# A change to a kernel

A Trainium2 kernel in raw Bass. Each change is traced through the code before it is run; then its result is given, and at the end why.

## The inputs

From the reference program:

~~~python
D_MODEL = 1024
BATCH = 1
SEQ = 512
DEPTH = 2
CHUNK = 64
N_MIXERS = 2
RWKV_HEAD = 64
RWKV_HEADS = D_MODEL // RWKV_HEAD
DECAY_LORA = 64
AAA_LORA = 64
MV_LORA = 32
GATE_LORA = 160
GN_EPS = 64e-5
CONV_WIDTH = 31
FFN_CONV_WIDTH = 3
D_FF = 2816
MEM_TOKENS = 256
XATTN_HEADS = 4
XATTN_HEAD_DIM = D_MODEL // XATTN_HEADS
NORM_EPS = 1e-6
LN_EPS = 1e-5
DEPTH_2 = 1
Q_BLOCK = 128
GLA_HEADS = 4
GLA_DK = 64
GLA_DV = 128
GLA_LOWRANK = 16
GLA_TAU = 16.0
FOX_HEADS = 8
FOX_HD = 64
CONV_W = 3
EPS = 1e-6
GLA_WIDTH = GLA_HEADS * GLA_DV
FOX_WIDTH = FOX_HEADS * FOX_HD
IN_SPLITS = (GLA_HEADS * GLA_DK, GLA_HEADS * GLA_DK, GLA_WIDTH, GLA_WIDTH, GLA_LOWRANK,
             FOX_WIDTH, FOX_WIDTH, FOX_WIDTH, FOX_HEADS, D_MODEL, D_MODEL)
IN_COLS = sum(IN_SPLITS)
IN_OFFSETS = tuple(int(v) for v in np.cumsum(IN_SPLITS)[:-1])
_drawn_inputs = setup_inputs
def setup_inputs(seed=0):
    out = dict(first_inputs(seed))
    for name, value in second_inputs(seed + 1).items():
        if name != "x":
            out[name + "_2"] = value
    return out
def setup_inputs(seed=0):
    import zlib
    import numpy as np
    out = dict(_drawn_inputs(seed))
    spreads = {}
    factors = {'mem_norm_g': 4.211,
     'norm_xattn_g': 6.365,
     'rwkv_w1': 2.908,
     'rwkv_w2': 2.832,
     'rwkv_ln_b': 3.326,
     'conv_b_in': 4.234,
     'conv_ln_b': 4.352,
     'conv_b_out': 2.736,
     'norm_mix_g_2': 3.566,
     'gla_alpha_b_2': 3.462,
     'gla_out_norm_g_2': 8.0,
     'fox_q_norm_g_2': 8.0,
     'fox_k_norm_g_2': 8.0,
     'gate_b_2': 3.801,
     'norm_ffn_g_2': 12.033,
     'conv_b_2': 16.646,
     'norm_final_g_2': 7.821}
    for name, (base, spread) in spreads.items():
        noise = np.random.default_rng([zlib.crc32(name.encode()), seed]).standard_normal(out[name].shape)
        drawn = base * np.exp(spread * noise) if base else spread * noise
        out[name] = __import__('jax').numpy.asarray(drawn.astype(out[name].dtype))
    for name, factor in factors.items():
        out[name] = (out[name] * factor).astype(out[name].dtype)
    return out
~~~

## The kernel

This version passes the check below. Parts that the changes do not touch are left out, as marked.

~~~python
from contextlib import ExitStack
import numpy as np
import concourse.bass as bass
from concourse import mybir
F32 = mybir.dt.float32
F32R = mybir.dt.float32r
ALU = mybir.AluOpType
ACT = mybir.ActivationFunctionType
AX = mybir.AxisListType
P = 128
D = 1024
KT = D // P
T = 512
MEM = 256
# ... lines 15 to 17 left out
SLOTS = 4
CH = 64
NCH = T // CH
CONVW = 31
HALF = 256
# ... lines 23 to 36 left out
UNIT0 = {}
_u = 0
for _name, _n in STREAM:
    UNIT0[_name] = _u
# ... lines 41 to 60 left out
def constants():
# ... lines 62 to 82 left out
    centre = f((s + 64) % P == t) - f((s // 64) != (t // 64)) / 64
# ... lines 84 to 97 left out
class Chain:
    def __init__(self, eng, sem):
        self.eng, self.sem, self.base, self.n, self.at = eng, sem, 0, 0, None
    def step(self, ins):
        ins.then_inc(self.sem, 1)
        self.n += 1
    def wait(self, back=0):
        v = self.base + self.n - back
        self.eng.wait_ge(self.sem, v if self.at is None else self.at + v)
    def enter(self, i, stride):
        self.base, self.n, self.at = self.base + self.n, 0, i * stride
    def leave(self, rounds, stride):
        assert self.n == stride, (self.n, stride)
        self.base, self.n, self.at = self.base + stride * rounds, 0, None
# ... lines 112 to 118 left out
    def norm(self, stage, split=True):
        n = KT if split else 0
        self.take(stage, sq=KT, rstd=1, split=n, val=n)
    def __call__(self, stage, what):
        return self.first[stage, what]
def build_program(nc, dram):
    plan = Plan()
# ... lines 126 to 132 left out
        plan.take(stage, tile=n)
# ... lines 134 to 172 left out
    with ctx:
# ... lines 174 to 176 left out
        def at(name, shape, dtype, offset):
            assert offset + size(shape) <= nc.sbuf_usable_end, (name, offset)
            return nc.alloc_sbuf_tensor_at(name, shape, dtype, offset=offset)
# ... lines 180 to 183 left out
        def sem(name):
            return ctx.enter_context(nc.semaphore(name))
# ... lines 186 to 191 left out
        acth = place("acth", [P, KT, T], F32R)
        actl = place("actl", [P, KT, T], F32R)
# ... lines 194 to 198 left out
        tmp = place("tmp", [P, 2, T])
        sq_at = cursor[0]
        sq = place("sq", [P, 2, T])
        rstd_at = cursor[0]
        rstd = place("rstd", [P, T])
        zone = cursor[0]
        ident, ones, blk64 = (common[:, j * P:(j + 1) * P] for j in range(3))
        b_eps, b_ln, b_gn, b_rn, b_q, b_eps2 = (eps[:, j:j + 1] for j in range(6))
# ... lines 207 to 209 left out
        def pc(name, k=0):
            c = k + PCOL[name]
            return par[:, c:c + 1] if isinstance(c, int) else par[:, bass.ds(c, 1)]
        cursor[0] = zone
        seqs = place("seqs", [P, 5, 16, 4, CH])
        seq = {n: seqs[:, j] for j, n in enumerate("wakrv")}
        v_at = cursor[0] - 16384
        yx_at = cursor[0]
        mixl = {0: place("mixl", [P, KT, T], F32R), 1: actl, 2: at("mixl_a", [P, KT, T], F32R, zone + 16384)}
        mixh = {0: at("mixh", [P, KT, T], F32R, v_at), 1: acth, 2: at("mixh_w", [P, KT, T], F32R, zone)}
        MIX_TO = {"k": 1, "w": 2, "r": 0, "a": 2, "g": 2, "v": 1}
        bsel = at("bsel", [P, 4, P], F32, rstd_at)
        gmidh = place("gmidh", [P, 2, T], F32R)
        gmidl = place("gmidl", [P, 2, T], F32R)
        mid_at = cursor[0]
        bonus = place("bonus", [8, 2, T])
        midh, midl = at("midh", [P, T], F32R, mid_at), at("midl", [P, T], F32R, mid_at + 2048)
        mid_all, gmid_all = at("mid_all", [P, T], F32, mid_at + 2048), at("gmid_all", [P, 2, T], F32, mid_at - 4096)
        plast = place("plast", [P, 16, 4])
        selk = place("selk", [P, 4, 8])
        kk, cs = (at("prep_" + n, [P, 4, T], F32, xt_at + 8192 * j) for j, n in enumerate(("kk", "cs")))
# ... lines 231 to 233 left out
        room = [[act_at, act_at + 32768], [yx_at, yx_at + 16384], [xt_at, xt_at + 16384], [tmp_at, tmp_at + 10240]]
        def core(name, shape):
            r = next(r for r in room if r[0] + size(shape) <= r[1])
            r[0] += size(shape)
            return at("core_" + name, shape, F32, r[0] - size(shape))
        def both(name, *shape):
            return [core(f"{name}{g}", [P, *shape, CH]) for g in range(2)]
        c_core = place("c_core", [P, 7, CH])
        m_n16, m_a, m_be, ident64 = c_core[:, 0, :], c_core[:, 1:4, :], c_core[:, 4:6, :], c_core[:, 6, :]
        ND, AN0, CC, AT, TF, XX, UU, SS, VS = (both(n, 4) for n in ("nd", "an", "cc", "at", "tf", "x", "u", "s", "vs"))
# ... lines 244 to 252 stand in the diff
        vtok = place("vtok", [P, 2, D])
        delta1 = place("delta1", [P, 2, T])
        smax, snegm, ssum, srec = (place("soft_" + n, [P, 4, 4]) for n in ("max", "negm", "sum", "rec"))
        cursor[0] = zone + 32768
        mem = place("mem", [P, KT, MEM])
        memh = place("memh", [P, KT, MEM], F32R)
        query = place("query", [P, KT, T])
        prob = place("prob", [P, 2, 4, MEM])
        probt = place("probt", [P, 2, 2, T])
        assert cursor[0] == yx_at
        cursor[0] = yx_at + 2048
# ... lines 264 to 266 left out
        headl = at("headl", [P, KT, T], F32R, zone + 32768)
        cursor[0] = zone
# ... lines 269 to 272 left out
        delta2 = at("delta2", [P, 2, T], F32, cu_at)
        acc_y, acc_x = (at("acc_" + n, [P, T], F32, cu_at + 8256 + 2048 * j) for j, n in enumerate("yx"))
        cursor[0] = zone + 49152
# ... lines 276 to 313 left out
        bank = [psum[:, i, :] for i in range(8)]
# ... lines 315 to 318 left out
        def key_square(j):
            return sq[:, j, :] if j < 2 else tmp[:, j - 2, :] if j < 4 else kk[:, j - 4, :]
        raw_in = [sem(f"raw_in{i}") for i in range(SLOTS)]
        x_in = [sem(f"x_in{j}") for j in range(4)]
        par_in, common_in, selk_in, ccore_in, cpost_in, xagain_in = (
            sem(n) for n in ("par_in", "common_in", "selk_in", "ccore_in", "cpost_in", "xagain_in"))
        split_hi = sem("split_hi")
        split_done = sem("split_done")
        units_used = sem("units_used")
        tile_full = sem("tile_full")
        evacuated = sem("evacuated")
# ... lines 330 to 332 left out
        val_ready, hi_ready, lo_ready = sem("val_ready"), sem("hi_ready"), sem("lo_ready")
        mid_split = sem("mid_split")
        x_ready = sem("x_ready")
        sum_mm, acc_ready = sem("sum_mm"), sem("acc_ready")
        dve_chain, act_chain = sem("dve_chain"), sem("act_chain")
        bsel_in, kss_ready, rn_ready, bsel_mm, kk_ready = (
            sem(n) for n in ("bsel_in", "kss_ready", "rn_ready", "bsel_mm", "kk_ready"))
        scan_ready, decay_ready = sem("scan_ready"), sem("decay_ready")
# ... lines 341 to 348 stand in the diff
        vt_mm, vt_ready = sem("vt_mm"), sem("vt_ready")
        sc_mm, smax_ready, p_exp, p_ready = sem("sc_mm"), sem("smax_ready"), sem("p_exp"), sem("p_ready")
        pt_mm, pt_v, pt_a = sem("pt_mm"), sem("pt_v"), sem("pt_a")
        conv_ready, gate_ready = sem("conv_ready"), sem("gate_ready")
        diag_ready, tap_mm, tap_ready = sem("diag_ready"), sem("tap_mm"), sem("tap_ready")
        pad_ready, sig_ready, glu_ready, u_ready, mean_mm, uc_ready = (
# ... lines 355 to 365 left out
        UC = SLOTS
        SC = 2
        def numbered(names, per=1, first=()):
            done = list(first) + [(what, c + ahead) for c in range(-1, NCH) for what, ahead in names
                                  if 0 <= c + ahead < NCH and (what, c + ahead) != ("S", NCH - 1)]
            return {step: per * (n + 1) for n, step in enumerate(done)}
        IN_AT = numbered((("M2", 1), ("M4", 1), ("M8", 1), ("T4", 1), ("S", 0), ("AM", 1), ("T32", 1), ("KM", 1)), 2)
        X_AT = numbered((("X", 0), ("U", 0), ("N", 2), ("Y", 0), ("TT", 1), ("T32", 1), ("Z", 1), ("T64", 1)), 2, [("N", 0)])
        ACT_AT = numbered((("M2", 1), ("X", 0), ("M4", 1), ("U", 0), ("M8", 1), ("Y", 0), ("TT", 1), ("AM", 1),
                           ("Z", 1), ("KM", 1), ("AN", 2)), 1, [("AN", 0)])
        DVE_AT = numbered((("M4", 1), ("M8", 1), ("T4", 1), ("S", 0), ("CC", 1), ("N", 2), ("T32", 1), ("BE", 1), ("T64", 1)),
# ... lines 377 to 387 left out
        def _(sp):
            for j in range(4):
                sp.dma_start(xt[:, 2 * j:2 * j + 2, 1:T + 1], dram["x"][:, 2 * j:2 * j + 2, :]).then_inc(x_in[j], 16)
            sp.dma_start(common[:, :], dram["c_common"]).then_inc(common_in, 16)
            sp.dma_start(par[:, :], dram["par"]).then_inc(par_in, 16)
            with sp.Fori(0, UNITS // SLOTS) as i:
                for s in range(SLOTS):
                    sp.wait_ge(split_done, i * SLOTS + s + 1)
                    sp.dma_start(raw[:, s, :], dram["weights"][i * SLOTS + s]).then_inc(raw_in[s], 16)
        @block.gpsimd
        def _(pool):
# ... lines 399 to 421 left out
            pool.sem_inc(split_done, UC)
# ... lines 423 to 437 left out
        def _(pe):
            pe.sem_inc(units_used, UC)
            pe.sem_inc(sq_used, SC)
            pe.sem_inc(bonus_mm, SC)
            def product(out, slot, b, hi, lo, start, stop, rows=slice(0, P)):
                w_h, w_l = wh[rows, slot, b * P:(b + 1) * P], wl[rows, slot, b * P:(b + 1) * P]
                for w, m, first, last in ((w_h, hi, start, False), (w_h, lo, False, False), (w_l, hi, False, stop)):
                    for n in range(0, out.shape[1], HALF):
                        ins = pe.matmul(out[:, n:n + HALF], w, m[:, n:n + HALF], start=first and n == 0,
                                        stop=last and n + HALF >= out.shape[1])
                return ins
# ... lines 449 to 454 left out
            def dense(stage, source, hi, lo, n=T, units=None, skip=0, also=None):
                u0, t0 = UNIT0[stage] + skip, plan(stage, "tile") + skip
# ... lines 457 to 480 left out
            def down(stage, source, hi, lo):
                u0, t0 = UNIT0[stage], plan(stage, "tile")
# ... lines 483 to 519 left out
            u, t0, f0 = UNIT0["w2a2"], plan("w2a2", "tile"), plan("w2a2", "full")
# ... lines 521 to 628 left out
            def core_round(i, c, n):
# ... lines 630 to 667 left out
                for g in range(2):
                    if n:
                        pe.wait_ge(core_a[g], when(ACT_AT, "M4", i, 1))
                        pe.wait_ge(core_v[g], when(DVE_AT, "M4", i, 1))
# ... lines 672 to 680 left out
                for g in range(2):
                    if n:
                        pe.wait_ge(core_a[g], when(ACT_AT, "M8", i, 1))
                        pe.wait_ge(core_v[g], when(DVE_AT, "M8", i, 1))
# ... lines 685 to 699 left out
                for g in range(2):
                    if c:
                        pe.wait_ge(core_a[g], when(ACT_AT, "Y", i, 0))
                        pe.wait_ge(core_v[g], when(DVE_AT, "S", i, 0))
                    else:
                        pe.wait_ge(core_v[g], when(DVE_AT, "T4", i, 1))
# ... lines 706 to 710 left out
                def keys_free(g):
                    if n > 1:
                        pe.wait_ge(core_v[g], when(DVE_AT, "N", i, 2))
                    else:
                        pe.wait_ge(core_v[g], when(DVE_AT, "CC", i, 1))
# ... lines 716 to 727 left out
                pe.wait_ge(core_v[0], when(DVE_AT, "T32", i, 1))
# ... lines 729 to 734 left out
                pe.wait_ge(core_v[1], when(DVE_AT, "T32", i, 1))
# ... lines 736 to 753 left out
            for g in range(2):
                for q in range(4):
                    core_n(g, q, lambda q: seq["a"][:, 8 * g, q, :], lambda q: seq["w"][:, 8 * g, q, :])
            core_round(-1, 0, 2)
            with pe.Fori(0, NCH - 2) as i:
                core_round(i, 2, 2)
            core_round(NCH - 2, 2, 1)
            core_round(NCH - 1, 2, 0)
# ... lines 762 to 794 stand in the diff
            def values_by_token(l):
                for mt in range(2):
                    for c in range(2):
                        for j in range(4):
                            ins = pe.transpose(bank[4 + 2 * mt + c][:, j * P:(j + 1) * P],
                                               vals[:, 4 * c + j, mt * P:(mt + 1) * P], ident)
                        ins.then_inc(vt_mm, 1)
# ... lines 802 to 808 left out
            def attention(l):
# ... lines 810 to 816 left out
                if l == 0:
                    dense("q0", "norm_x0", acth, actl, units=4)
# ... lines 819 to 821 left out
                    dense("q0", "norm_x0", acth, actl, units=4, skip=4)
# ... lines 823 to 834 left out
                for h in range(4):
# ... lines 836 to 850 left out
                    for dt in range(2):
# ... lines 852 to 856 left out
                        ins.then_inc(tile_full, 1)
# ... lines 858 to 903 left out
            def hybrid():
# ... lines 905 to 1045 left out
                u0, t0 = UNIT0["branch"], plan("branch", "tile")
# ... lines 1047 to 1070 left out
        def _(act):
# ... lines 1072 to 1075 left out
            def weight_high(u, i=None, per=SLOTS):
                if isinstance(i, int):
                    u, i = u + i * per, None
                    if u >= UNITS:
                        return
                s = u % SLOTS
                if i is None:
                    act.wait_ge(units_used, u + 1)
                    act.wait_ge(raw_in[s], 16 * (u // SLOTS) + 16)
                else:
                    act.wait_ge(units_used, i * per + (u + 1))
                    act.wait_ge(raw_in[s], i * (16 * (per // SLOTS)) + (16 * (u // SLOTS) + 16))
                    hold()
                act.activation(wh[:, s, :], raw[:, s, :], ACT.Identity).then_inc(split_hi, 1)
# ... lines 1090 to 1119 left out
            def high_part(stage, to, n=T, count=KT):
                g0, v0 = plan(stage, "split"), plan(stage, "val")
# ... lines 1122 to 1127 left out
            def bank_of(t):
                return bank[t % 4]
            def used(stage, j=0):
                act.wait_ge(units_used, UNIT0[stage] + j + 1 + UC)
            def seq_tile(stage, i, name, j):
                used(stage, i)
                act.activation(seq[name][:, 8 * (j // 4):8 * (j // 4) + 8, j % 4, :],
                               bank_of(plan(stage, "tile") + i).rearrange("p (c t) -> p c t", t=CH),
                               ACT.Identity).then_inc(evacuated, 1)
                weight_high(UNIT0[stage] + i + SLOTS)
# ... lines 1138 to 1142 left out
            def deltas(stage, buf, per, bias=None, skip=0, count=8):
                t0, x0 = plan(stage, "tile"), plan(stage, "x") + skip
                with act.Fori(0, count // 4) as i:
                    for s in range(4):
# ... lines 1147 to 1149 left out
                        act.activation(buf[:, s % 2, :], bank_of(t0 + s)[:, :], ACT.Identity,
                                       bias=bias(i * 4 + s) if bias else 0.0).then_inc(evacuated, 1)
                        weight_high(UNIT0[stage] + skip + s + SLOTS, i)
            def deltas_normed(stage, buf, per, norm, gain=None, split=True, bias=None, h=acth):
                t0, x0, sq0 = plan(stage, "tile"), plan(stage, "x"), plan(norm, "sq")
                g0, v0 = (plan(norm, "split"), plan(norm, "val")) if split else (0, 0)
                n = 2 if gain else 1
                def four(i):
                    for s in range(4):
# ... lines 1159 to 1163 left out
                        act.activation(buf[:, s % 2, :], bank_of(t0 + s)[:, :], ACT.Identity,
                                       bias=bias(i * 4 + s) if bias else 0.0).then_inc(evacuated, 1)
                        weight_high(UNIT0[stage] + (s + 1) * per - 1 + SLOTS, i, 4 * per)
                        act.wait_ge(x_ready, i * 4 + (x0 + s + 1 + SC))
                        for j in range(n):
                            act.wait_ge(sq_used, i * (4 * n) + (sq0 + n * s + j + 1))
                            hold()
                            act.activation(sq[:, (n * s + j) % 2, :], x(i * 4 + s), ACT.Square,
                                           scale=pc(gain, i * 4 + s) if j else 1.0).then_inc(sq_ready, 1)
# ... lines 1173 to 1238 left out
            t0, f0 = plan("w2a2", "tile"), plan("w2a2", "full")
            for j in range(KT):
                act.wait_ge(tile_full, f0 + 2 * j + 2)
                for h, (to, bias) in enumerate((("w", "w0"), ("a", "a0"))):
                    act.activation(seq[to][:, 8 * (j // 4):8 * (j // 4) + 8, j % 4, :],
                                   bank_of(t0 + 2 * j + h).rearrange("p (c t) -> p c t", t=CH),
                                   ACT.Sigmoid, bias=pc(bias, j)).then_inc(evacuated, 1)
# ... lines 1246 to 1248 left out
            for j in range(KT):
                act.activation(key_square(j).rearrange("p (c t) -> p c t", t=CH), tile_of("k", j), ACT.Square,
                               scale=pc("k_k", j)).then_inc(sq_ready, 1)
# ... lines 1252 to 1254 left out
            chain.wait()
            act.activation(bonus[0:8, :, :], bonus[0:8, :, :], ACT.Exp, bias=eps[0:8, 3:4], scale=-0.5).then_inc(rn_ready, 1)
            def key_factor(k):
                act.activation(tmp[:, k % 2, :].rearrange("p (c t) -> p c t", t=CH), tile_of("a", k), ACT.Identity,
                               scale=pc("k_a", k), bias=omu[:, k + 6 * KT:k + 6 * KT + 1]).then_inc(factor_ready, 1)
            def powers(k):
# ... lines 1261 to 1267 left out
                act.activation(tile_of("w", k), tile_of("w", k), ACT.Exp, scale=-RSQRT_E).then_inc(decay_ready, 1)
# ... lines 1269 to 1271 left out
                seq_tile("rv"[j // KT], j % KT, "rv"[j // KT], j % KT)
                if j in POWERS_AFTER:
                    powers(POWERS_AFTER[j])
            def core_evac(g, to, b, c0, c1):
                src = psum.rearrange("p b t -> p (b t)")[:, (4 * g + b) * T + c0:(4 * g + b) * T + c1]
                act.activation(to, src.rearrange("p (j t) -> p j t", t=CH), ACT.Identity).then_inc(core_a[g], 1)
            def wide(buf):
                return buf.rearrange("p m q t -> p (m q) t")
            def core_copies(i, c, n):
# ... lines 1281 to 1287 left out
                for g in range(2):
                    if n:
# ... lines 1290 to 1292 left out
                        act.wait_ge(core_v[g], when(DVE_AT, "M4", i, 1))
# ... lines 1294 to 1301 left out
                if c:
                    for g in range(2):
                        act.wait_ge(core_x[g], when(X_AT, "Y", i, 0))
                        core_evac(g, seq["r"][:, i + 8 * g, :, :], 2, 0, 256)
                if not n:
                    return
                for g in range(2):
                    act.wait_ge(core_x[g], when(X_AT, "TT", i, 1))
                    core_evac(g, wide(TBZ[g][:, 1:3]), 1, 0, 512)
                    act.wait_ge(core_v[g], when(DVE_AT, "CC", i, 1))
                    core_evac(g, AT[g][:, :, :], 2, 256, 512)
                for g in range(2):
# ... lines 1314 to 1316 left out
                    act.activation(KTV[g].rearrange("p j (b q) t -> p b j (q t)", b=2),
                                   psum[:, 4 * g + 2:4 * g + 4, 256:512].rearrange("p b (j t) -> p b j t", j=2),
                                   ACT.Identity).then_inc(core_a[g], 1)
                    if n > 1:
                        next_blocks(g, i, 2)
            def next_blocks(g, i, ahead):
                act.wait_ge(core_v[g], when(DVE_AT, "N", i, ahead))
                act.activation(wide(AN[g]), wide(AN_NEXT[g]), ACT.Identity).then_inc(core_a[g], 1)
            for g in range(2):
                next_blocks(g, -1, 1)
            core_copies(-1, 0, 2)
# ... lines 1328 to 1370 stand in the diff
                high_part("norm_mem0", memh, MEM)
            deltas("o", delta0, 1, count=4)
            act.wait_ge(mem_in, 16)
            memory_norm()
            deltas("o", delta0, 1, skip=4, count=4)
            def evac(stage, to, func=ACT.Identity, n=T, count=None, skip=0, bias=None):
                u0, t0 = UNIT0[stage] + skip, plan(stage, "tile") + skip
                with act.Fori(0, (count or dict(STREAM)[stage]) // 4) as i:
                    for s in range(4):
                        act.wait_ge(units_used, i * 4 + (u0 + s + 1 + UC))
                        hold()
                        act.activation(to(i * 4 + skip + s), bank_of(t0 + s)[:, 0:n], func).then_inc(evacuated, 1)
                        weight_high(u0 + s + SLOTS, i)
            def stream_norm(l):
# ... lines 1385 to 1390 left out
                high_part(stage, acth)
            def values_by_token(l):
                for j in range(4):
                    act.wait_ge(vt_mm, 4 * l + j + 1)
                    act.activation(vtok[:, j // 2, (j % 2) * T:(j % 2 + 1) * T], bank[4 + j],
                                   ACT.Identity).then_inc(vt_ready, 1)
            def memory_side():
# ... lines 1398 to 1400 left out
                act.wait_ge(lo_ready, plan("norm_mem0", "split") + KT + SC)
                for part, kept in enumerate((memh, meml)):
                    act.dma_start(dram["memn"][part], kept[:, :, :].bitcast(F32)).then_inc(mem_out, 16)
                evac("kv0", lambda k: vals[:, k - 8, :], n=MEM, count=8, skip=8)
                values_by_token(0)
            def attention(l):
                def exps(h):
                    act.wait_ge(smax_ready, 4 * l + h + 1)
                    for tt in range(4):
                        ins = act.activation(prob[:, h % 2, tt, :],
                                             bank[4 + tt // 2][:, (tt % 2) * MEM:(tt % 2 + 1) * MEM], ACT.Exp,
                                             bias=snegm[:, h, tt:tt + 1], scale=1.0 / 16,
# ... lines 1413 to 1426 left out
                for h in range(4):
                    act.wait_ge(pt_mm, 4 * l + h + 1)
                    act.activation(probt[:, h % 2, 1, :], bank[7], ACT.Identity).then_inc(pt_a, 1)
                    if h < 2:
                        exps(h + 2)
                    for j in range(2 * h, 2 * h + 2):
                        t = plan(f"heads{l}", "tile") + j
                        act.wait_ge(tile_full, plan(f"heads{l}", "full") + j + 1)
                        act.wait_ge(lo_ready, g0 + j + 1)
                        act.activation(tmp[:, (g0 + j) % 2, :], bank_of(t), ACT.Identity).then_inc(evacuated, 1)
                        act.wait_ge(evacuated, t + 1 + UC)
                        act.activation(headh[:, j, :], tmp[:, (g0 + j) % 2, :], ACT.Identity).then_inc(hi_ready, 1)
                deltas_normed(f"xo{l}", delta1, 1, f"norm_ffn{l}")
            def ffn(l):
                total_rms(f"norm_ffn{l}")
                up, c0 = f"up{l}", plan(f"up{l}", "conv")
                g0, v0 = plan(up, "split"), plan(up, "val")
                per = 2 if l < 2 else 1
                with act.Fori(0, FT // 2) as i:
# ... lines 1446 to 1451 left out
                    for s in range(2):
                        act.wait_ge(val_ready, i * 2 + (v0 + s + 1))
                        hold()
                        act.activation(hidh[:, i * 2 + s, :], tmp[:, (g0 + s) % 2, :],
                                       ACT.Identity).then_inc(hi_ready, 1)
# ... lines 1457 to 1460 left out
            def convolution():
# ... lines 1462 to 1466 left out
                def gates(k):
# ... lines 1468 to 1470 left out
                    act.activation(glu[:, k, :], glu[:, k, :], ACT.Sigmoid,
                                   bias=pc("conv_b_in", k + KT)).then_inc(sig_ready, 1)
                def diagonals(k0):
                    for k in (k0, k0 + 1):
                        if k >= 4:
                            act.wait_ge(tap_mm, k - 3)
                        for j in range(PETAPS):
                            ins = act.activation(diag[k % 2][:, j, :], ident, ACT.Identity,
                                                 scale=pc("conv_dw", k * CONVW + j))
# ... lines 1480 to 1532 left out
            def hybrid():
# ... lines 1534 to 1580 left out
                def fox_rms(j):
# ... lines 1582 to 1586 left out
                    for s in range(2):
                        chain.wait(1 - s)
                        act.activation(frs[:, s, :], frs[:, s, :], ACT.Exp, bias=b_q if j < 4 else 0.0,
                                       scale=-0.5).then_inc(frs_ready, 1)
# ... lines 1591 to 1627 left out
                def fox_exps(h):
# ... lines 1629 to 1631 left out
                    for qt in range(4):
                        b, o = ((4, 0), (4, P), (5, 0), (6, 0))[qt]
                        n = (qt + 1) * P
                        ins = act.activation(fp[:, h % 2, FOX_OFF[qt]:FOX_OFF[qt] + n], bank[b][:, o:o + n], ACT.Exp,
                                             bias=fneg[:, h, qt:qt + 1], accum_out=fsum[:, h, qt:qt + 1])
# ... lines 1637 to 1658 left out
                g0, v0 = plan("branch", "split"), plan("branch", "val")
# ... lines 1660 to 1682 left out
        def _(dve):
# ... lines 1684 to 1688 left out
            mul, add, sub = ALU.mult, ALU.add, ALU.subtract
            def bank_of(t):
                return bank[t % 4]
            def lows(stage, h, l, i, n=T):
                g = plan(stage, "split")
                for s in range(2):
                    dve.wait_ge(hi_ready, i * 2 + (g + s + 1))
                    dve.tensor_tensor(l[:, i * 2 + s, 0:n], tmp[:, (g + s) % 2, 0:n],
                                      h[:, i * 2 + s, 0:n].bitcast(F32), sub).then_inc(lo_ready, 1)
# ... lines 1698 to 1784 left out
            def seq_tile(name, half, q):
                return seq[name][:, 8 * half:8 * half + 8, q, :]
            def chunks(ap):
                return ap.rearrange("p (c t) -> p c t", t=CH)
            def cumulate(k):
                half, q = divmod(k, 4)
# ... lines 1791 to 1817 left out
            def decays(k):
                half, q = divmod(k, 4)
# ... lines 1820 to 1859 left out
            def core_first(g, back):
                chain.wait(back)
                dve.tensor_tensor(T1M[g][:, 0, :, :], ND[g][:, :, :], every(ident64), add).then_inc(core_v[g], 1)
            def core_add(g, b, half, to, other):
                dve.tensor_tensor(to, quarter(bank[4 * g + b], half), other, add).then_inc(core_v[g], 1)
            def core_state(g, i):
# ... lines 1866 to 1869 left out
                chain.wait()
                dve.tensor_tensor(s_, s_, keep, mul).then_inc(core_v[g], 1)
            def core_sums(i, c, n):
# ... lines 1873 to 1881 left out
                def outputs_mask(g):
                    dve.wait_ge(core_in[g], when(IN_AT, "AM", i, 1))
                    dve.tensor_tensor(CC[g][:, :, :], quarter(bank[4 * g + 2], 0), every(m_be[:, 1, :]),
                                      mul).then_inc(core_v[g], 1)
                def merged(g):
# ... lines 1887 to 1889 left out
                    dve.tensor_tensor(TBZ[g][:, 1, :, :], quarter(bank[4 * g + 1], 1), TBZ[g][:, 1, :, :],
                                      add).then_inc(core_v[g], 1)
# ... lines 1892 to 1918 left out
                for g in range(2):
                    dve.wait_ge(core_a[g], when(ACT_AT, "KM", i, 1))
                    for j in range(2):
                        ins = dve.tensor_tensor(
                            BE[g][:, j, :, :].rearrange("p (b q) t -> p b q t", b=2),
                            psum[:, 4 * g + 2:4 * g + 4, j * P:(j + 1) * P].rearrange("p b (q t) -> p b q t", t=CH),
                            m_be[:, j, :].rearrange("p (b q t) -> p b q t", b=1, q=1).to_broadcast([P, 2, 2, CH]), mul)
                    ins.then_inc(core_v[g], 1)
                    dve.wait_ge(core_x[g], when(X_AT, "T64", i, 1))
# ... lines 1928 to 1931 left out
                core_between(g, 0)
                core_between(g, 1)
                core_first(g, 0)
            core_sums(-1, 0, 2)
            with dve.Fori(0, NCH - 2) as i:
                chain.enter(i, 4)
# ... lines 1938 to 1966 stand in the diff
                normed("norm_mem0", lambda k: mem[:, k, :], lambda k: pc("mem_norm_g", k), memh, meml, MEM)
            residual("o", delta0, count=4)
            memory_norm()
            residual("o", delta0, skip=4, count=4)
            def attention(l):
                if l == 0:
                    normed("norm_x0", x, lambda k: pc("norm_xattn_g", k))
                else:
                    dve.wait_ge(rstd_ready, plan("norm_x1", "rstd") + 1)
                def queries(j0, j1):
                    for j in range(j0, j1):
                        dve.wait_ge(units_used, UNIT0["q1"] + j + 1 + UC)
                        dve.tensor_tensor(query[:, j, :], bank_of(plan("q1", "tile") + j), rstd[:, :],
                                          mul).then_inc(evacuated, 1)
                def soft_max(h):
                    dve.wait_ge(sc_mm, 4 * l + h + 1)
                    chain.step(dve.tensor_reduce(smax[:, h, :], psum[:, 4:6, :].rearrange(
                        "p b (a m) -> p (b a) m", m=MEM), AX.X, ALU.max))
                    chain.wait()
                    dve.tensor_scalar(snegm[:, h, :], smax[:, h, :], -1.0 / 16, None, mul).then_inc(smax_ready, 1)
                def head_lows(h):
                    for j in range(2 * h, 2 * h + 2):
                        dve.wait_ge(hi_ready, g0 + j + 1)
                        dve.tensor_tensor(headl[:, j, :], tmp[:, (g0 + j) % 2, :], headh[:, j, :].bitcast(F32),
                                          sub).then_inc(lo_ready, 1)
# ... lines 1992 to 2000 left out
                for h in range(4):
# ... lines 2002 to 2004 left out
                    chain.wait()
# ... lines 2006 to 2016 left out
            def ffn(l):
                dve.memset(cu[:, :, 0:2], 0.0).then_inc(pad_ready, 1)
                dve.wait_ge(pad_ready, l + 1)
                t0, u0, c0 = plan(f"up{l}", "tile"), UNIT0[f"up{l}"], plan(f"up{l}", "conv")
                g0, v0 = plan(f"up{l}", "split"), plan(f"up{l}", "val")
                dve.wait_ge(rstd_ready, plan(f"norm_ffn{l}", "rstd") + 1)
                def scaled(i, s):
                    dve.wait_ge(units_used, i * 4 + (u0 + s + 1 + UC))
                    if l < 2 or s % 2 == 0:
                        dve.wait_ge(conv_ready, i * 4 + (c0 + s + 1) if l < 2 else i * 2 + (c0 + s // 2 + 1 + UC - 2))
                    else:
                        dve.wait_ge(val_ready, i * 2 + (v0 - 1 + s // 2))
                    dve.tensor_tensor(cu[:, s, 2:T + 2], bank_of(t0 + s), rstd[:, :], mul).then_inc(evacuated, 1)
# ... lines 2030 to 2032 left out
                with dve.Fori(0, FT // 2) as i:
# ... lines 2034 to 2040 left out
                    for s in range(4):
                        col = (i * 2 + s // 2) * 3 + ((s % 2) * FT * 3 + l * 2 * FT * 3)
                        to = (cv if s % 2 else cg)[:, s // 2, :]
                        chain.wait(3)
                        chain.step(dve.scalar_tensor_tensor(out=to, in0=cu[:, s, 1:T + 1], scalar=pc("ffn_dw", col + 1),
                                                            in1=to, op0=mul, op1=add))
                    for s in range(4):
                        col = (i * 2 + s // 2) * 3 + ((s % 2) * FT * 3 + l * 2 * FT * 3)
                        to = (cv if s % 2 else cg)[:, s // 2, :]
                        chain.wait(3 - s)
                        dve.scalar_tensor_tensor(out=to, in0=cu[:, s, 0:T], scalar=pc("ffn_dw", col),
                                                 in1=to, op0=mul, op1=add).then_inc(conv_ready, 1)
                    for s in range(2):
                        dve.wait_ge(gate_ready, i * 2 + (c0 // 2 + s + 1))
                        dve.wait_ge(conv_ready, i * 4 + (c0 + 2 * s + 2 + UC))
                        dve.wait_ge(lo_ready, i * 2 + (g0 + s + 1))
# ... lines 2057 to 2171 left out
            def hybrid():
                t0, u0 = plan("in2", "tile"), UNIT0["in2"]
# ... lines 2174 to 2294 left out
                t0, u0, f0 = plan("branch", "tile"), UNIT0["branch"], plan("branch", "full")
# ... lines 2296 to 2308 left out
            def ffn2(scaled):
                t0, v0, g0 = plan("up2", "tile"), plan("up2", "val"), plan("up2", "split")
# ... lines 2311 to 2366 left out
def pack(i):
# ... lines 2368 to 2370 left out
    g2 = padded(g("rwkv_g2")[0], 2 * P, D)
# ... lines 2372 to 2427 left out
def kernel(**inputs):
# ... lines 2429 to 2432 left out
    dram = {n[3:]: nc.dram_tensor(n, a.shape, F32, kind="ExternalInput").ap() for n, a in arrays.items()}
    dram["out"] = nc.dram_tensor("out_x", (P, KT, T), F32, kind="ExternalOutput").ap()
    dram["memn"] = nc.dram_tensor("memn", (2, P, KT, MEM), F32, kind="Internal").ap()
# ... lines 2436 to 2439 left out
~~~

## The check

Each version is built for the chip and then run in the instruction-level simulator with its race detector on. The run must end, and the outputs must be finite and agree with the reference within bounds. A version can fail by a data race, a semaphore race, a deadlock, NaN or inf, wrong values, a read of memory that it has not written, or a refusal by the build. The simulator fills memory that was never written with NaN and refuses most reads of bytes that still belong to an earlier tile.

## Change 1, to the kernel above

~~~diff
--- before.py
+++ after.py
@@ -244,9 +244,10 @@
         T1M, TBZ, WRE = both("t1m", 3, 4), both("tbz", 3, 4), both("wre", 4, 3)
         AN_NEXT, AN, BE, KTV, WA, WR, AK = (both(n, 2, 4) for n in ("an_next", "an12", "be", "ktv", "wa", "wr", "ak"))
         c_post = at("c_post", [P, 5, P], F32, yx_at)
-        grs = at("grs", [P, KT, T], F32, zone)
         delta0 = at("delta0", [P, 2, T], F32, yx_at + 10240)
-        g_all = at("g_all", [P, KT, T], F32, zone + 16384)
+        grs = at("grs", [P, 4, T], F32, zone + 16384)
+        bselr = at("bselr", [8, 4, P], F32R, yx_at + 14336)
+        bonus_h, bonus_l = (at("bonus_" + n, [8, 2, T], F32R, zone + 8192 + 4096 * j) for j, n in enumerate("hl"))
         cursor[0] = zone
         keys = place("keys", [P, KT, MEM])
         vals = place("vals", [P, KT, MEM])
@@ -341,8 +342,8 @@
         bonus_mm, bonus_out, factor_ready = sem("bonus_mm"), sem("bonus_out"), sem("factor_ready")
         prep_done = sem("prep_done")
         core_in, core_x, core_v, core_a, core_s = ([sem(f"core_{e}{g}") for g in range(2)] for e in ("in", "x", "v", "a", "s"))
-        mean_pe, var_pe, post_v, post_sq, post_ln, post_a = (
-            sem(n) for n in ("mean_pe", "var_pe", "post_v", "post_sq", "post_ln", "post_a"))
+        mean_pe, var_pe, post_v, post_sq, post_ln, post_a, post_y, bonus_pe, bonus_split = (
+            sem(n) for n in ("mean_pe", "var_pe", "post_v", "post_sq", "post_ln", "post_a", "post_y", "bonus_pe", "bonus_split"))
         act_held, pe_held = sem("act_held"), sem("pe_held")
         out_in = sem("out_in")
         mem_in, mem_out, mem_back = sem("mem_in"), sem("mem_out"), sem("mem_back")
@@ -762,33 +763,47 @@
             for g in range(2):
                 pe.wait_ge(core_v[g], DVE_AT["T64", NCH - 1])
                 pe.wait_ge(core_a[g], ACT_AT["Y", NCH - 1])
-            for j in range(KT):
-                u, t = UNIT0["g2"] + j // 4, plan("g2", "tile") + j
-                pe.wait_ge(mid_split, 3)
-                if j % 4 == 0:
+            def centre(k):
+                half, q = divmod(k, 4)
+                if k >= 2:
+                    pe.wait_ge(post_y, k - 1)
+                pe.matmul(bank[4 + k % 2], c_post[:, 4, :], seq["r"][:, 8 * half:8 * half + 8, q, :], start=True,
+                          stop=True).then_inc(mean_pe, 1)
+            def variance(k):
+                pe.wait_ge(post_sq, k + 1)
+                if k >= 2:
+                    pe.wait_ge(post_ln, k - 1)
+                pe.matmul(bank[6 + k % 2], blk64, sq[:, k % 2, :], start=True, stop=True).then_inc(var_pe, 1)
+            def bonus_spread(k):
+                half, q = divmod(k, 4)
+                if k >= 4:
+                    pe.wait_ge(post_v, k - 3)
+                for n in range(0, T, HALF):
+                    pe.matmul(bank[k % 4][:, n:n + HALF], bselr[:, q, :], bonus_h[:, half, n:n + HALF], start=n == 0, stop=False)
+                for n in range(0, T, HALF):
+                    ins = pe.matmul(bank[k % 4][:, n:n + HALF], bselr[:, q, :], bonus_l[:, half, n:n + HALF], start=False, stop=n > 0)
+                ins.then_inc(bonus_pe, 1)
+            pe.wait_ge(cpost_in, 16)
+            centre(0)
+            centre(1)
+            pe.wait_ge(bonus_split, 3)
+            for k in range(KT):
+                bonus_spread(k)
+                variance(k)
+                if k + 2 < KT:
+                    centre(k + 2)
+            pe.wait_ge(mid_split, 3)
+            for k in range(KT):
+                u, t = UNIT0["g2"] + k // 4, plan("g2", "tile") + k
+                if k % 4 == 0:
                     split_unit(u)
                 free_bank(t)
+                if k < 4:
+                    pe.wait_ge(post_v, k + 5)
                 for b in range(2):
-                    mm_ = product(bank[t % 4][:, :], u % SLOTS, 2 * (j % 4) + b, gmidh[:, b, :], gmidl[:, b, :],
+                    mm_ = product(bank[t % 4][:, :], u % SLOTS, 2 * (k % 4) + b, gmidh[:, b, :], gmidl[:, b, :],
                                   b == 0, b == 1)
-                mm_.then_inc(units_used if j % 4 == 3 else tile_full, 1)
-            pe.wait_ge(cpost_in, 16)
-            pe.wait_ge(evacuated, plan("g2", "tile") + 8 + UC)
-            for k in range(KT + 2):
-                if k < KT:
-                    half, q = divmod(k, 4)
-                    if k >= 2:
-                        pe.wait_ge(post_v, k - 1)
-                    pe.matmul(bank[k % 2][:, :], c_post[:, 4, :], seq["r"][:, 8 * half:8 * half + 8, q, :], start=True, stop=True)
-                    pe.matmul(bank[6 + k % 2][:, :], c_post[0:8, q, :], bonus[0:8, half, :],
-                              start=True, stop=True).then_inc(mean_pe, 1)
-                if k >= 2:
-                    n = k - 2
-                    pe.wait_ge(post_sq, n + 1)
-                    if n >= 4:
-                        pe.wait_ge(post_ln, n - 3)
-                    pe.matmul(bank[2 + n % 4][:, :], blk64, sq[:, n % 2, :], start=True, stop=True).then_inc(var_pe, 1)
-            pe.wait_ge(post_ln, KT)
+                mm_.then_inc(units_used if k % 4 == 3 else tile_full, 1)
             dense("o", "post", acth, actl, units=4)
             norm_sum("norm_mem0", MEM)
             dense("o", "post", acth, actl, units=4, skip=4)
@@ -1328,43 +1343,59 @@
             with act.Fori(0, NCH - 2) as i:
                 core_copies(i, 2, 2)
             core_copies(NCH - 2, 2, 1)
+            for g in range(2):
+                act.wait_ge(core_v[g], DVE_AT["T64", NCH - 1])
+            act.dma_start(c_post[:, :, :], dram["c_post"].rearrange("p (k m) -> p k m", k=5)).then_inc(cpost_in, 16)
             core_copies(NCH - 1, 2, 0)
             for g in range(2):
-                act.wait_ge(core_v[g], DVE_AT["T64", NCH - 1])
                 act.wait_ge(core_a[g], ACT_AT["Y", NCH - 1])
+            act.wait_ge(cpost_in, 16)
+            act.activation(bselr[:, :, :], c_post[0:8, 0:4, :], ACT.Identity).then_inc(bonus_split, 1)
+            act.activation(bonus_h[:, :, :], bonus[0:8, :, :], ACT.Identity).then_inc(bonus_split, 1)
             act.dma_start(xt[:, :, 1:T + 1], dram["x"]).then_inc(xagain_in, 16)
             act.dma_start(mem[:, :, :], dram["mem"]).then_inc(mem_in, 16)
-            act.dma_start(c_post[:, :, :], dram["c_post"].rearrange("p (k m) -> p k m", k=5)).then_inc(cpost_in, 16)
-            for j in range(KT):
-                if j % 4 == 3:
-                    act.wait_ge(units_used, UNIT0["g2"] + j // 4 + 1 + UC)
-                else:
-                    act.wait_ge(tile_full, plan("g2", "full") + 1 + 3 * (j // 4) + j % 4)
-                act.activation(g_all[:, j, :], bank_of(plan("g2", "tile") + j)[:, :],
-                               ACT.Identity).then_inc(evacuated, 1)
-                if j % 4 == 3:
-                    weight_high(UNIT0["g2"] + j // 4 + SLOTS)
             g0, v0 = plan("post", "split"), plan("post", "val")
-            def post_ln_(k):
-                act.wait_ge(var_pe, k + 1)
-                act.activation(grs[:, k, :], bank[2 + k % 4][:, :], ACT.Ln, bias=b_gn, scale=1.0 / CH).then_inc(post_ln, 1)
-            for k in range(KT):
+            def squared(k):
                 half, q = divmod(k, 4)
-                act.wait_ge(post_v, k + 1)
+                act.wait_ge(mean_pe, k + 1)
                 if k >= 2:
                     act.wait_ge(var_pe, k - 1)
-                act.activation(sq[:, k % 2, :].rearrange("p (c t) -> p c t", t=CH),
-                               seq["r"][:, 8 * half:8 * half + 8, q, :], ACT.Square).then_inc(post_sq, 1)
-                if k >= 2:
-                    post_ln_(k - 2)
-            post_ln_(KT - 2)
-            post_ln_(KT - 1)
-            for k in range(KT):
+                act.activation(sq[:, k % 2, :], bank[4 + k % 2], ACT.Square).then_inc(post_sq, 1)
+                act.activation(seq["r"][:, 8 * half:8 * half + 8, q, :], bank[4 + k % 2].rearrange("p (c t) -> p c t", t=CH),
+                               ACT.Identity, scale=pc("ln_g", k)).then_inc(post_y, 1)
+            def logarithm(k):
+                act.wait_ge(var_pe, k + 1)
+                if k >= 4:
+                    act.wait_ge(val_ready, v0 + k - 3)
+                act.activation(grs[:, k % 4, :], bank[6 + k % 2], ACT.Ln, bias=b_gn, scale=1.0 / CH).then_inc(post_ln, 1)
+            def factor(k):
                 act.wait_ge(post_ln, k + 1)
-                act.activation(grs[:, k, :], grs[:, k, :], ACT.Exp, scale=-0.5).then_inc(post_a, 1)
-            for k in range(KT):
+                act.activation(grs[:, k % 4, :], grs[:, k % 4, :], ACT.Exp, scale=-0.5).then_inc(post_a, 1)
+            def post_high(k):
                 act.wait_ge(val_ready, v0 + k + 1)
                 act.activation(acth[:, k, :], tmp[:, (g0 + k) % 2, :], ACT.Identity).then_inc(hi_ready, 1)
+            for k in range(4):
+                squared(k)
+                if k:
+                    logarithm(k - 1)
+            logarithm(3)
+            for k in range(4, 6):
+                squared(k)
+                factor(2 * k - 8)
+                factor(2 * k - 7)
+            for k in range(6, 8):
+                squared(k)
+                post_high(k - 6)
+            for k in range(4, 8):
+                logarithm(k)
+                if k % 2:
+                    post_high(2 + k // 6)
+            for k in range(4, 8):
+                factor(k)
+            for k in range(4, 8):
+                post_high(k)
+            for k in range(2):
+                weight_high(UNIT0["g2"] + k + SLOTS)
             def memory_norm():
                 square("norm_mem0", lambda k: mem[:, k, :], MEM)
                 rsqrt("norm_mem0", b_eps, MEM)
@@ -1938,29 +1969,40 @@
                 core_sums(i, 2, 2)
                 chain.leave(NCH - 2, 4)
             core_sums(NCH - 2, 2, 1)
+            dve.wait_ge(bonus_split, 2)
+            dve.tensor_tensor(bonus_l[:, :, :], bonus[0:8, :, :], bonus_h[:, :, :].bitcast(F32), sub).then_inc(bonus_split, 1)
+            g0, u0, f0 = plan("post", "split"), UNIT0["g2"], plan("g2", "full")
+            def bonus_value(k):
+                v_ = seq_tile("v", k // 4, k % 4)
+                dve.wait_ge(bonus_pe, k + 1)
+                dve.tensor_tensor(v_, chunks(bank[k % 4]), v_, mul).then_inc(post_v, 1)
+            def post_value(n):
+                y_, v_ = (seq_tile(m, n // 4, n % 4) for m in "rv")
+                dve.wait_ge(post_a, n + 1)
+                dve.wait_ge(post_y, n + 1)
+                chain.step(dve.tensor_tensor(y_, chunks(grs[:, n % 4, :]), y_, mul))
+                dve.wait_ge(post_v, n + 1)
+                chain.wait()
+                chain.step(dve.tensor_tensor(v_, y_, v_, add))
+                if n % 4 == 3:
+                    dve.wait_ge(units_used, u0 + n // 4 + 1 + UC)
+                else:
+                    dve.wait_ge(tile_full, f0 + 1 + 3 * (n // 4) + n % 4)
+                dve.wait_ge(lo_ready, g0 + n + 1)
+                chain.wait()
+                dve.scalar_tensor_tensor(out=chunks(tmp[:, (g0 + n) % 2, :]), in0=v_, scalar=pc("ln_b", n),
+                                         in1=chunks(bank_of(plan("g2", "tile") + n)), op0=add, op1=mul).then_inc(val_ready, 1)
+            def post_low(k):
+                dve.wait_ge(hi_ready, g0 + k + 1)
+                dve.sem_inc(evacuated, 1)
+                dve.tensor_tensor(actl[:, k, :], tmp[:, (g0 + k) % 2, :], acth[:, k, :].bitcast(F32), sub).then_inc(lo_ready, 1)
             for k in range(KT):
-                y_, v_ = (seq_tile(n, k // 4, k % 4) for n in "rv")
-                dve.wait_ge(mean_pe, k + 1)
-                dve.tensor_copy(y_, chunks(bank[k % 2]))
-                dve.tensor_tensor(v_, chunks(bank[6 + k % 2]), v_, mul).then_inc(post_v, 1)
-            dve.wait_ge(evacuated, plan("g2", "tile") + 8 + UC)
-            dve.wait_ge(post_v, KT)
-            for k in range(0, KT, 2):
-                y_, v_ = ([seq_tile(n, k // 4, (k + s) % 4) for s in range(2)] for n in "rv")
-                for s in range(2):
-                    dve.wait_ge(post_a, k + s + 1)
-                    chain.step(dve.scalar_tensor_tensor(out=y_[s], in0=y_[s], scalar=pc("ln_g", k + s),
-                                                        in1=chunks(grs[:, k + s, :]), op0=mul, op1=mul))
-                for s in range(2):
-                    chain.wait(1)
-                    chain.step(dve.scalar_tensor_tensor(out=y_[s], in0=y_[s], scalar=pc("ln_b", k + s),
-                                                        in1=v_[s], op0=add, op1=add))
-                for s in range(2):
-                    chain.wait(1 - s)
-                    dve.wait_ge(lo_ready, plan("post", "split") + k + s + 1)
-                    dve.tensor_tensor(chunks(tmp[:, (plan("post", "split") + s) % 2, :]), y_[s],
-                                      chunks(g_all[:, k + s, :]), mul).then_inc(val_ready, 1)
-                lows("post", acth, actl, k // 2)
+                bonus_value(k)
+            for k in range(KT):
+                post_value(k)
+                if k:
+                    post_low(k - 1)
+            post_low(KT - 1)
             dve.wait_ge(xagain_in, 16)
             def memory_norm():
                 dve.wait_ge(mem_in, 16)
~~~

### Trace

1. The diff, in order.
   - Buffers: `grs` shrinks to 4 slots at zone+16384, and `g_all` goes. `bselr` is new at yx_at+14336, and `bonus_h`/`bonus_l` are new at zone+8192 and zone+12288.
   - Semaphores: `post_y`, `bonus_pe` and `bonus_split` are new.
   - PE: `centre` uses banks 4-5, `variance` banks 6-7 and `bonus_spread` banks 0-3. The g2 products now come after all of these.
   - ACT: the `c_post` DMA is issued earlier, the g2 copies go, and the `squared`/`logarithm`/`factor`/`post_high` order is new. Both `weight_high` calls come at the end.
   - DVE: `bonus_l`, `bonus_value`, `post_value` and `post_low` are new, and `evacuated` is incremented here.

2. Space. seqs takes 5 x 16384 bytes from zone, so w is at 0, a at 16384, k at 32768, r at 49152 and v at 65536, and yx_at is zone+81920. `mixl` takes yx_at to +16384, so gmidh starts at +16384, gmidl at +20480 and bonus at +24576. `c_post` takes yx_at+0..2560, `delta0` 10240..14336 and `bselr` 14336..16384. `bonus_h` and `bonus_l` end at zone+16384, where the 8192 bytes of `grs` begin. None of the new areas overlap each other.

3. What does the earlier `c_post` DMA overwrite? Filling the rooms in order: the act room takes nine 2048-byte pairs (18432), T1M to 24576 and TBZ to 30720. WRE0 (3072) does not fit and goes to yx_at+0..3072. So `c_post` lands on WRE0. ACT now issues the DMA after T64 of the last chunk, before the last Y is known to be done. Whether the last round still reads WRE0 is decided by left-out lines of `core_round`. This stays open and carries no verdict.

4. `bselr` lies on BE1 (yx_at+14336..16384), and the two bonus halves lie on part of w. ACT writes them after `act.wait_ge(core_a[g], ACT_AT["Y", NCH - 1])` for both g, and that evacuation follows the PE's Y matmuls. The last reads of BE visible by the names come before it. These overwrites close on that wait.

5. `bonus_split`: `bselr` gives 1 and `bonus_h` gives 2. DVE waits for 2, writes `bonus_l` and gives 3, and PE waits for 3. All three operands are F32R in SBUF on partitions 0-7. The spread starts with `start=n == 0`, which clears the bank's bits; the half at n=256 with start False then overwrites, as the Trainium skill's PSUM page states for clear bits. Four matmuls give hi plus lo. Nothing is wrong here.

6. Arithmetic. ACT stores centred*ln_g in r. DVE multiplies it by rstd, adds bonus*v, then adds ln_b and multiplies by the g2 bank. The old form was (y*ln_g*rstd + ln_b + v)*g, so the value is the same.

7. Banks on the first trips. `centre(2)` waits for post_y 1 before reusing bank 4. `variance(2)` waits for post_ln 1 before reusing bank 6. `squared(2)` waits for var_pe 1 before reusing sq slot 0. `bonus_spread(4)` waits for post_v 1 before reusing bank 0. All four counts match their readers.

8. `evacuated` in `post_low(k)`: the wait `hi_ready, g0 + k + 1` follows ACT's `val_ready, v0 + k + 1`, so the instruction that read the g2 bank has completed before `dve.sem_inc(evacuated, 1)`. Eight increments replace the eight removed, so the total is kept.

9. Can the three queues all advance? ACT starts with squared(0), squared(1), logarithm(0), squared(2), logarithm(1), squared(3), logarithm(2), logarithm(3). PE runs spread(0), variance(0), centre(2), and so on. logarithm(3) needs var_pe 4; variance(3) needs post_sq 4 and post_ln 2, and centre(4) before it needs post_y 3. All are met, and post_ln reaches 4.

10. Middle trip. ACT runs squared(4), factor(0), factor(1), squared(5), factor(2), factor(3). squared(5) needs mean_pe 6 and var_pe 4. PE's centre(5) needs post_y 4, which is met. variance(4) needs post_sq 5 and post_ln 3, and variance(5) needs post_sq 6 and post_ln 4, all met. centre(6) and centre(7) need post_y 5 and 6, also met.

11. ACT then reaches `for k in range(6, 8): squared(k); post_high(k - 6)`. squared(6) needs mean_pe 7 and var_pe 5 and completes, so post_sq is 7. Next is post_high(0), which is `act.wait_ge(val_ready, v0 + 0 + 1)`. So far `post_ln` has had four increments, from logarithm(0) to logarithm(3); logarithm(4) comes later in ACT's queue.

12. PE at k=6: spread(6) needs post_v 3, which DVE supplies from `bonus_value`. variance(6) has post_sq 7. Then comes `if k >= 2: pe.wait_ge(post_ln, k - 1)`, which asks for 5. The value is 4, and only logarithm(4) raises it.

13. Can val_ready v0+1 arrive without PE? DVE post_value(0) waits for post_a 1, post_y 1 and post_v 1, all met, then for `dve.wait_ge(tile_full, f0 + 1 + 3 * (n // 4) + n % 4)`, that is f0+1. The replaced ACT reader used that same number for the first g2 tile, so that tile's increment is the one it needs. PE issues the g2 products only after its whole `for k in range(KT)` loop, so they sit behind variance(6). DVE holds before it can increment `val_ready`.

14. Could ACT pass post_high(0) out of order? The Trainium skill's engine pages give ACT a strict FIFO queue and let PE pull only LDWEIGHTS ahead, so neither a held wait nor a matmul is bypassed. The cycle is: PE variance(6) waits for post_ln 5 from logarithm(4); logarithm(4) is queued behind post_high(0); post_high(0) waits for val_ready from DVE post_value(0); post_value(0) waits for tile_full from the first g2 product; and that product is queued behind variance(6).

15. Remaining places. In the later ACT order, post_high(1) would meet the same missing increments. The final `weight_high` calls need units_used from g2, which is also unreachable. Weight slots for g2 itself were filled ahead by the rv tiles, so supply is not the cause.

16. Ranking. The wait cycle of step 14 holds on every schedule, with every increment in it printed. The `c_post` placement on WRE0 is only possible, and rests on left-out lines. The forecast is that the run stops with PE, ACT and DVE waiting on one another.

Verdict before the run: it deadlocks (chance of passing: 3 in 100).

### Result

The version deadlocked.

~~~text
DeadlockException: Deadlock detected!
simulate(): machine quiescent with 20 timeline(s) still parked — deadlock:
  Core 0: ACT waits for DVE, DVE waits for PE, PE waits for ACT.
  The program has branches, so an instruction said to be still to come may never run.
  Core 0: ACT is stuck at I-14177 (Activation, kernel.py:1376): val_ready (Sem125) is 48 and must be >= 49. DVE I-17944 (TensorScalarPtr, kernel.py:1993) would add 1, but comes 6 instructions after I-17934, where DVE is stuck; 31 more instructions would add to it.
  Core 0: DVE is stuck a
~~~

## Trying a fix

Step 14 found this cycle. ACT's val_ready at 48, needing 49, is `post_high(0)`; DVE's increment is behind I-17934, and DVE's line is cut. Products 0 to 3 must precede `variance(6)`; reordering ACT alone fails because `logarithm(4)` also waits for val_ready 49.

~~~diff
--- before.py
+++ after.py
@@ -790,5 +790,6 @@
             for k in range(KT):
                 bonus_spread(k)
-                variance(k)
+                if k < 6:
+                    variance(k)
                 if k + 2 < KT:
                     centre(k + 2)
@@ -796,4 +797,7 @@
             for k in range(KT):
                 u, t = UNIT0["g2"] + k // 4, plan("g2", "tile") + k
+                if k == 4:
+                    variance(6)
+                    variance(7)
                 if k % 4 == 0:
                     split_unit(u)
~~~

Products 0 to 3 now need only spreads and `post_v`, so DVE reaches `val_ready`, and `logarithm(4)` and `logarithm(5)` release variances 6 and 7. Those come before products 4 to 7, whose banks await `post_low`, the last behind `logarithm(7)`. No count changes. The risks are faults hidden so far: the `c_post` bytes on WRE0 and the tile-to-bank offset behind `post_v, k + 5`, both resting on left-out lines. A pass is likely. Chance of passing: 84 in 100.

The patched version passed the check.

The run confirms that the cycle is gone; no chip ran the patched version. The patch cures it: variances 6 and 7 now stand between products 3 and 4, and `bonus_spread(7)` no longer stands behind `variance(6)`.

- "Products 0 to 3 must precede `variance(6)`" is false: 0 and 1 suffice in this ACT order, and `variance(7)` needs no more.
- "need only spreads and `post_v`" is false: `mid_split`, `split_unit` and `free_bank` hold them too.

## Why change 1 failed

The deciding rule is that a queue cannot pass a held wait. The Trainium skill's engine pages give it: ACT and DVE are strict FIFO, and PE pulls only LDWEIGHTS ahead. A chip would hang too.

Before the change, the g2 products preceded all the variances, and `g_all` kept their results. `grs` had `KT` slots, so no logarithm waited for a value to be consumed.

The trace in hindsight. The forecast was right. Steps 11 and 12 decided it.

Step 13 is right that DVE holds before it can increment `val_ready`, but wrong to place that hold at `tile_full`. Step 14 is wrong in "post_value(0) waits for tile_full from the first g2 product", and step 16 takes that over. DVE runs all eight `bonus_value` calls first, and `bonus_value(7)` needs `bonus_pe` 8 against 7, so `post_value(0)` is never reached. `bonus_spread(7)` stands behind `variance(6)`, and this closes the cycle that stopped the run; the `tile_full` wait of step 14 would have held DVE next. The try took over step 14 without correcting this.

Step 4 is false in "ACT writes them" for `bonus_l`: DVE writes it, after `bonus_split` 2, which ACT gives only after the same wait.

The steps also omit the `val_ready` wait inside `logarithm(4)`, a second closing of the cycle, which the try found.

Steps 3 and 4 rested on left-out readers. The early `c_post` DMA of step 3 and the overwrites of step 4 stand unchanged in the patched version, which settles those doubts for the simulator.

To carry over. When loops over several engines are software-pipelined and reordered, walk each queue to its first unmet wait, including loops that must finish before the awaited producer starts. Check that a slot-reuse wait in the middle does not depend, through the other engines, on work queued behind that same wait.
